# Residual block: gated depthwise convolution, linear recurrence and gated feed-forward network

A Trainium2 kernel in Tile, and a series of changes to it. Each change is traced through the code, then its result is given.

The kernel runs one residual block over 512 tokens. A normalised input is projected by `in_mm` in the sequence given by `ORDER`, feeding a convolution branch (`beside`) and a recurrent branch (`gates`, `recur`, `rg`); both are gated, mixed by a seven-product scheme, normalised again and sent through a feed-forward network. TensorE multiplies high and low parts into six `mm` and two `cv` PSUM banks, ScalarE and VectorE evacuate and split them, GpSimd computes low parts of weights, and the DMA queues stream weights through `raw` and `wsum` tiles. Activations live in [128, 512] SBUF tiles of the tags `long`, `short` and `gate`. Dependencies, semaphores and slot releases are generated by the framework; `issue_after` and `manual_schedule` pin parts of the order.

## The inputs

The reference program's inputs, by name, type and shape:

~~~text
x: float32 [1, 512, 1024]
norm1_g: float32 [1, 1024]
w_in: float32 [1, 1024, 6656]
b_in: float32 [1, 6656]
conv_dw_w: float32 [1, 31, 1024]
conv_dw_b: float32 [1, 1024]
conv_ln_g: float32 [1, 1024]
conv_ln_b: float32 [1, 1024]
conv_w_out: float32 [1, 1024, 1024]
conv_b_out: float32 [1, 1024]
lru_conv_w: float32 [1, 4, 1280]
lru_conv_b: float32 [1, 1280]
lru_wa: float32 [1, 16, 80, 80]
lru_ba: float32 [1, 1280]
lru_wx: float32 [1, 16, 80, 80]
lru_bx: float32 [1, 1280]
lru_lambda: float32 [1, 1280]
lru_w_out: float32 [1, 1280, 1024]
w_mix_out: float32 [1, 1024, 1024]
norm2_g: float32 [1, 1024]
ffn_w1: float32 [1, 1024, 2816]
ffn_w3: float32 [1, 1024, 2816]
ffn_w2: float32 [1, 2816, 1024]
norm_f_g: float32 [1024]
~~~

## The kernel

This version passes the check below. Parts that the changes do not touch are left out, as marked.

~~~python
from contextlib import ExitStack
import concourse.bass as bass
import concourse.tile as tile
from concourse import mybir
from concourse.masks import make_identity
from concourse._compat import with_exitstack
F32 = mybir.dt.float32
F32R = mybir.dt.float32r
AF = mybir.ActivationFunctionType
ALU = mybir.AluOpType
P = 128
T = 512
D = 1024
DC = 1024
DR = 1280
DF = 2816
KC = 31
KL = 4
EPS = 1e-6
LRU_C = 8.0
NH, HB = 16, 80
NT = T // P
ND = D // P
NR = DR // P
NF = DF // P
SLOTS, SHORT, GATES = 59, 5, 6
RAW = 4
HL = 5
AHEAD = 4
WARM = 14
FEW, MANY = 32, 112
LAG = 12
STARTED = ((0, 2, 4), (5, 7, 9, 10))
BEGUN = tuple(k for ks in STARTED for k in ks)
ADDED = tuple(k for k in BEGUN if k)
WIDE = tuple(range(1, 11))
APART = (("b21", 9), ("b21", 10))
SUMS_FROM, SUMS_AHEAD = 7, 3
GATES_AT = 6
SEED_AT = 4
LATE_FIRST, LATE_AHEAD = 4, 2
SUMS_AT, SUMS_STEP, SUMS_LAG, STORE_LAG = 4, 3, 2, 4
ROWS = [
    ("norm1_g", 8), ("lru_lambda", 10), ("b_in", 52), ("lru_ba", 10), ("lru_bx", 10),
    ("conv_dw_b", 8), ("conv_ln_g", 8), ("conv_ln_b", 8), ("conv_b_out", 8), ("lru_conv_b", 10),
    ("norm2_g", 8), ("lru_conv_w", 40), ("conv_dw_w", 248),
]
N_FIRST = 5
def gate_pieces():
    out = []
    for j in range(5):
# ... lines 52 to 54 left out
        for h in heads:
            c0, c1 = max(lo, HB * h), min(hi, HB * (h + 1))
            main.append((c0 - lo, c1 - c0, c0 - lo, c1 - c0, h, c0 - HB * h, c0 - HB * h))
            for r0, r1 in ((HB * h, c0), (c1, HB * (h + 1))):
                if r1 > r0:
                    assert r0 // P == (r1 - 1) // P
                    runs.append((at, r1 - r0, r0 // P, r0 % P))
                    blocks.append((at, r1 - r0, c0 - lo, c1 - c0, h, r0 - HB * h, c0 - HB * h))
                    at += r1 - r0
        assert at == (112 if j % 2 else FEW)
        out.append((main, runs, blocks))
    return out
@with_exitstack
def tile_block(ctx, tc, a, out):
    nc = tc.nc
    pool = lambda name, bufs, **k: ctx.enter_context(tc.tile_pool(name=name, bufs=bufs, **k))
    consts = pool("consts", 1)
    raws = pool("raws", RAW)
    hls = pool("hls", HL)
    wsums = pool("wsums", 2)
    psum = pool("psum", 6, space=bass.MemoryType.PSUM)
    psum2 = pool("psum2", 2, space=bass.MemoryType.PSUM)
    def tiles(tag, bufs):
        p_ = pool(tag, bufs)
        return lambda name, dtype=F32: p_.tile([P, T], dtype, tag=tag, name=name)
    longt, shortt, gatet = tiles("long", SLOTS), tiles("short", SHORT), tiles("gate", GATES)
    def pairt(name, dtype=F32R):
        return longt(f"{name}h", dtype), longt(f"{name}l", dtype)
    def bank(name):
        return psum.tile([P, T], F32, tag="mm", name=name)
    def bank2(name):
        return psum2.tile([P, T], F32, tag="cv", name=name)
    vec, act, pe, pool_e = nc.vector, nc.scalar, nc.tensor, nc.gpsimd
    newest = {}
    def sub(eng, o, x, y):
        return eng.tensor_tensor(out=o, in0=x, in1=y, op=ALU.subtract)
    def split_to(h, l, full, eng, copy=act.copy):
        copy(h, full)
        if eng is vec and "tie" in newest:
            with tc.issue_after(newest["tie"]):
                last = sub(eng, l, full, h.bitcast(F32))
        else:
            last = sub(eng, l, full, h.bitcast(F32))
        if eng is pool_e:
            newest["sub"] = last.ins
        return h, l, last
    def split(name, full, eng, p_=None, copy=act.copy):
        p_ = p_ or pairt(name)
        return split_to(*p_, full, eng, copy)[:2]
    chunks = []
    held = {}
    emitted = [0]
    def wchunk(key, src, kt, cols, where="hl", lo=pool_e, after=None):
        chunks.append((key, src, kt, cols, where, lo, after))
    class Later:
        def tensor_tensor(self, **operands):
            self.operands = operands
    class InHalves:
        def tensor_tensor(self, out, in0, in1, op):
            for cs in (slice(0, T), slice(T, 2 * T)):
                last = pool_e.tensor_tensor(out=out[:, cs], in0=in0[:, cs], in1=in1[:, cs], op=op)
            return last
    def emit_chunk(copy=act.copy, lo_by=None):
# ... lines 118 to 125 left out
        else:
            raw = raws.tile([P, 1024], F32, tag="raw", name=f"raw_{key}")
# ... lines 128 to 140 left out
        elif where != "long":
            hl = hls.tile([P, 2, 1024], F32R, tag="hl", name=f"hl_{key}")
# ... lines 143 to 151 left out
    def emit_to(n, copy=act.copy, lo_by=None):
        while emitted[0] < min(len(chunks), n):
            emit_chunk(copy, lo_by)
    def weights(key, ahead=AHEAD):
        i = next(i for i, c in enumerate(chunks) if c[0] == key)
        emit_to(i + 1 + ahead)
        return held.pop(key)
    w_in = a["w_in"][0].rearrange("(k p) n -> p k n", p=P)
    def w_in_chunk(m):
        wchunk(f"in{m}", w_in[:, :, m * P : (m + 1) * P], ND, P)
    GLU, RX, RG, GA, GB = 0, 16, 26, 36, 44
    pieces = gate_pieces()
    dram = ctx.enter_context(tc.tile_pool(name="dram", bufs=1, space=bass.MemoryType.DRAM))
    both = dram.tile([DR, 2 * HB], F32, tag="both", name="both")
    gate_rows = both.rearrange("r (g n) -> r g n", g=2)
    def load_gates():
      with tc.issue_after(newest["load"]):
        for gi, name in enumerate(("lru_wa", "lru_wx")):
            nc.sync.dma_start(gate_rows[:, gi, :], a[name][0].rearrange("h r n -> (h r) n"))
# ... lines 171 to 173 left out
        def load(raw):
            pool_e.memset(raw[:, :512], 0.0)
            v = gate_view(raw[:, :512])
            for ei, blk in ((0, main), (1, blocks)):
                for r, nr, c, ncol, h, hr, hc in blk:
                    at_ = HB * (h + 8 * (j // 5)) + hr
                    nc.sync.dma_start(v[r : r + nr, :, ei, c : c + ncol], gate_rows[at_ : at_ + nr, :, hc : hc + ncol])
        def below(rv, h):
            if j % 5 % 2 == 0:
                x, y_ = (gate_view(v)[:, :, 1, :] for v in (rv, h))
                vec.tensor_copy(y_[FEW : 2 * FEW], x[:FEW])
                sub(pool_e, y_[2 * FEW : 3 * FEW], x[:FEW], y_[:FEW].bitcast(F32))
        wchunk(f"gate{j}", load, 1, 512, after=below)
    ORDER = """u0 u1 rx0 rx1 gb0 rx2 u2 g0 rx3 gb1 g1 u3 rx4 g2 gb2 r0 r1 u4 g3 rx5 rg0 g4 rx6 rg1 r2 r3 u5 g5 rx7
        gb3 rg2 rx8 g6 rg3 u6 r4 r5 g7 rx9 gb4 rg4 u7 g8 r6 r7 rg5 gb5 g9 rg6 gb6 r8 r9 rg7 gb7 ga0 rg8 ga1 rg9
        ga2 ga3 ga4 ga5 ga6 ga7""".split()
    ORDER = [(t.rstrip("0123456789"), int(t.lstrip("abcdefghijklmnopqrstuvwxyz"))) for t in ORDER]
# ... lines 191 to 205 left out
    class Quartered:
        def __init__(self, name, w, kh, lo, parts=()):
# ... lines 208 to 210 left out
            self.sums = [dram.tile([P, len(kept) * T], F32, tag=f"{name}s_{k}", name=f"{name}s_{k}") for k in range(kh)]
            self.at = {}
            def quarter(n, k):
                if n[0] == "t":
                    return self.sums_at(n, k)
                i, h = int(n[1]) - 1, int(n[2]) - 1
                return w[:, k + kh * i, h * T : (h + 1) * T]
            def chunk(key, of):
                def load(raw_t):
                    for i, q in enumerate(of):
                        nc.sync.dma_start(raw_t[:, i * T : (i + 1) * T], quarter(*q))
                for i, q in enumerate(of):
                    self.at[q] = (f"{name}{key}", i)
                wchunk(f"{name}{key}", load, len(of), T, lo=lo)
# ... lines 225 to 231 left out
        def sums_at(self, n, k, c0=0, c1=T):
            at = T * [n_ for n_ in ("t2", "t1", "t4", "t3") if n_ not in self.parts].index(n)
            return self.sums[k][:, at + c0 : at + c1]
        def order(self):
            return [j for k in range(self.kh) for j in (k, k + self.kh)]
# ... lines 237 to 249 left out
        def make_sums(self, k):
            q = [raws.tile([P, 1024], F32, tag="raw", name=f"{self.name}ws{k}_{i}") for i in range(2)]
# ... lines 252 to 266 left out
    KF = NF // 2
    def f_quarter(n, k, w_, c0, c1):
        c, j = 4 * (int(n[1]) - 1), k + KF * (int(n[2]) - 1)
        return w_[:, c + c0 : c + c1, j * P : (j + 1) * P]
    f_raw = {}
    def f_load(n, k, raw=None):
        if raw is None:
            p_, tag = (wsums, "wsum") if n in ("b12", "b22") else (raws, "raw")
            raw = p_.tile([P, 1024], F32, tag=tag, name=f"raw_f{n}_{k}")
        for i, w_ in enumerate((w1, w3)):
            nc.sync.dma_start(raw[:, i * T : (i + 1) * T].rearrange("p (k n) -> p k n", k=4), f_quarter(n, k, w_, 0, 4))
        f_raw[n, k] = raw
    def f_sum(n, k):
        o, x = {"t1": ("b12", "b11"), "t2": ("b12", "b22"), "t3": ("b11", "t2"), "t4": ("b21", "t2")}[n]
        q, y = f_raw[o, k], f_raw[x, k]
        if n == "t3":
            sub(vec, q, y, q)
        elif n == "t4" and k in ADDED:
            pool_e.dma_start(out=q, in_=y, accum_op=ALU.add)
        else:
            vec.tensor_tensor(out=q, in0=q, in1=y, op=ALU.add)
        f_raw[n, k] = q
# ... lines 289 to 304 left out
        def after(rv, h):
            if n == "t1":
                f_sum("t2", k)
                f_sum("t3", k)
            if n == ("t1" if k in ADDED else "b22") and again:
                f_sum("t4", k)
            elif n == "b21" and not again:
                f_sum("t4", k)
# ... lines 313 to 317 left out
    F_PAIRS = list(range(KF))
    F_ORDER = []
# ... lines 320 to 327 left out
    def make_out_sums():
# ... lines 329 to 331 left out
        while todo or sums_due:
# ... lines 333 to 335 left out
            if todo and n >= SUMS_AT and (n - SUMS_AT) % SUMS_STEP == 0:
                k, c = todo.pop(0)
                raw = wsums.tile([P, 1024], F32, tag="wsum", name=f"ows{k}_{c}")
# ... lines 339 to 344 left out
                def sums(raw=raw, k=k, c=c):
                    q11, q12, q21, q22 = (raw[:, 256 * m : 256 * m + 256] for m in range(4))
                    with tc.issue_after(newest["sub"]):
                        sub(pool_e, q22, q22, q12)
                        sub(pool_e, q12, q12, q11)
                        pool_e.tensor_tensor(out=q11, in0=q22, in1=q11, op=ALU.add)
                        sub(pool_e, q21, q21, q11)
                def store(raw=raw, k=k, c=c):
                    with tc.issue_after(newest["load"]):
                        nc.sync.dma_start(
                            outq.sums[k][:, :].rearrange("p (m n) -> p m n", m=4)[:, :, c : c + 256],
                            raw.rearrange("p (m n) -> p m n", m=4),
                        )
# ... lines 358 to 361 left out
    x2_kept = [[dram.tile([P, T], F32, tag=f"x2k{t}{h}", name=f"x2k{t}{h}") for h in range(2)] for t in range(NT)]
    n_rows = sum(n for _, n in ROWS)
    n_first = sum(n for _, n in ROWS[:N_FIRST])
    par = consts.tile([P, n_rows], F32, name="par")
    starts = (0, ROWS[0][1], n_first)
    def row_at(c):
        b = sum(c >= s_ for s_ in starts) - 1
        return b + (c - starts[b]) // P, (c - starts[b]) % P
# ... lines 370 to 381 left out
    def load_rows(i):
        lo, m, src = parts[i]
        b, r = row_at(lo)
        nc.sync.dma_start(rowt[b][r : r + m, :P], src)
    x_nat = a["x"].rearrange("b (t p) d -> p (b t) d", p=P)
    x_rows = [wsums.tile([P, 2 * T], F32, tag="wsum", name=f"x{t}") for t in range(2)]
    xt = [[v[:, h * T : (h + 1) * T] for h in range(2)] for v in x_rows]
    xt += [[longt(f"x{t}{h}") for h in range(2)] for t in range(2, NT)]
    def load_x(t):
        if t < len(x_rows):
            nc.sync.dma_start(x_rows[t], x_nat[:, t, :])
            return
        for h in range(2):
            nc.sync.dma_start(xt[t][h], x_nat[:, t, h * T : (h + 1) * T])
    eps_t = consts.tile([P, 1], F32, name="eps_t")
    vec.memset(eps_t, EPS)
    warm = consts.tile([P, 1], F32, name="warm")
    act.activation(warm, eps_t, AF.Sqrt)
    ident = consts.tile([P, P], F32, name="ident")
    make_identity(nc, ident)
    ones = consts.tile([P, P], F32, name="ones")
    vec.memset(ones, 1.0)
    onesr = consts.tile([P, P], F32R, name="onesr")
# ... lines 405 to 411 left out
    load_rows(first[0])
    def rows_turned(c0, c1, now=True):
        pt = bank2(f"par_ps{c0}")
        for c in range(c0, c1, P):
            m = min(P, c1 - c)
            pe.transpose(pt[:, c - c0 : c - c0 + m], rowt[row_at(c)[0]][:m, :P], ident[:m, :m])
        if now:
            vec.tensor_copy(par[:, c0:c1], pt[:, : c1 - c0])
        return pt
    def pc(name, i):
        return par[:, col[name] + i : col[name] + i + 1]
    def mm3(ps, ws, xs, lo_behind=0):
        n = 3 * len(ws)
        i = 0
        three = [((wh, xh), (wh, xl), (wl, xh)) for (wh, wl), (xh, xl) in zip(ws, xs)]
        if lo_behind:
            his, los = [q[:2] for q in three], [q[2:] for q in three]
            three = [q for k in range(len(ws) + lo_behind) for q in his[k : k + 1] + los[max(0, k - lo_behind) : max(0, k - lo_behind + 1)]]
        for l, r in (q for qs in three for q in qs):
            pe.matmul(ps, l, r, start=i == 0, stop=i == n - 1)
            i += 1
    def w_tiles(key, kt, ahead=AHEAD):
        h, l = weights(key, ahead)
        return [(h[:, k, :], l[:, k, :]) for k in range(kt)]
    stats = consts.tile([P, 3 * NT, 3], F32, name="stats")
    n_stats = [0]
    def rstd_begin(half, junk):
        i = n_stats[0]
        n_stats[0] += 1
        ss, r = stats[:, i, :2], stats[:, i, 2:3]
        act.activation(junk, half, AF.Square, accum_out=ss[:, 0:1])
        vec.tensor_scalar(out=ss[:, 0:1], in0=ss[:, 0:1], scalar1=1.0 / D, scalar2=EPS, op0=ALU.mult, op1=ALU.add)
        return ss, r
    def rstd_end(begun, half, junk):
        ss, r = begun
        act.activation(junk, half, AF.Square, accum_out=ss[:, 1:2])
        act.activation(r, ss[:, 1:2], AF.Sqrt, scale=1.0 / D, bias=ss[:, 0:1])
        vec.reciprocal(r, r)
        return r
    held_banks = {}
    def turn(ps, rows, hf, t, c):
        src = rows[2 * hf + t][c // 4][:, (c % 4) * P : (c % 4 + 1) * P]
        pe.transpose(ps[:, t * P : (t + 1) * P], src, ident)
    def turn_half(name, rows, gname, dest, hf, bk, some=range(ND), full=None):
        cs = slice(hf * 256, hf * 256 + 256)
        for c in some:
            if c in held_banks:
                ps = held_banks.pop(c)
                turn(ps, rows, hf, 1, c)
            else:
                ps = bk[c % len(bk)](f"{name}{hf}{c}")
                for t in range(2):
                    turn(ps, rows, hf, t, c)
            g = pc(gname, c)
            h, l = (v[:, cs] for v in dest[c])
            if full:
                f = full[c][:, cs]
                newest["half"] = act.activation(f, ps[:, :256], AF.Copy, scale=g).ins
                _, _, last = split_to(h, l, f, vec)
                continue
            if c == 0 and hf == 1:
                vec.tensor_scalar(out=h, in0=ps[:, :256], scalar1=g, scalar2=None, op0=ALU.mult)
            else:
                act.activation(h, ps[:, :256], AF.Copy, scale=g)
            last = vec.scalar_tensor_tensor(out=l, in0=ps[:, :256], scalar=g, in1=h.bitcast(F32), op0=ALU.mult, op1=ALU.subtract)
        return last.ins
    def parts_of(pair_tiles, cs=slice(0, T)):
        return [(h[:, cs], l[:, cs]) for h, l in pair_tiles]
    h1p = [pairt(f"h1{c}") for c in range(ND)]
    def norm1_begin(t):
        junk = [shortt(f"n1j{t}{h}") for h in range(2)]
        return rstd_begin(xt[t][0], junk[0]), junk
    def norm1_sums(t):
        ss, r = stats[:, n_stats[0], :2], stats[:, n_stats[0], 2:3]
        n_stats[0] += 1
        junk = [shortt(f"n1j{t}{h}") for h in range(2)]
        act.activation(junk[0], xt[t][0], AF.Square, accum_out=ss[:, 0:1])
        vec.tensor_tensor_reduce(
# ... lines 490 to 494 left out
    def norm1_scaled(t, h, r, eng=vec):
        v = xt[t][h]
        if eng is vec:
            vec.tensor_scalar(out=v, in0=v, scalar1=r, scalar2=None, op0=ALU.mult)
        else:
            act.activation(v, v, AF.Copy, scale=r)
    def norm1_rows(t, between=None, shared=False, begun=None):
        st, junk = begun or norm1_begin(t)
        if between:
# ... lines 504 to 515 left out
    HALVES = [slice(0, 256), slice(256, 512)]
    EARLY = 1
    LO_BEHIND = (2, ND)
    EARLY_IN = [(GLU + j + 8 * o) for j in range(EARLY) for o in range(2)]
    early = []
    def early_mm(i, hf):
        m = EARLY_IN[i]
        if hf == 0:
            early.append((m, w_tiles(f"in{m}", ND, 0), bank(f"z{m}")))
        _, ws, ps = early[i]
        mm3(ps[:, HALVES[hf]], ws, parts_of(h1p, HALVES[hf]), LO_BEHIND[i] if hf == 0 else 0)
    c4, c8 = (consts.tile([P, NR], F32, name=n) for n in ("c4", "c8"))
    bh = consts.tile([P, 2, NR], F32, name="bh")
    lru_t = consts.tile([P, 3, NR], F32, name="lru_t")
# ... lines 530 to 552 left out
    ET = mybir.EngineType
    with tc.manual_schedule(engines={ET.PE, ET.Activation, ET.DVE, ET.SP}):
        def turned_first(channels):
            for c in channels:
                held_banks[c] = (bank2 if c == 3 else bank)(f"tx0{c}")
                turn(held_banks[c], xt, 0, 0, c)
# ... lines 559 to 598 left out
    def b_in(m):
        return pc("b_in", m)
    ready = {m: ps for m, _, ps in early}
    def in_mm(m):
        if m in ready:
            return ready.pop(m)
        ws = w_tiles(f"in{m}", ND)
        ps = bank(f"z{m}")
        mm3(ps, ws, h1)
        return ps
    u = []
    un = []
    def dw(c, s):
        return pc("conv_dw_w", (KC - 1 - s) * 8 + c)
    def beside():
        tot = None
        for c0 in range(0, 8, 2):
            while len(u) < c0 + 2:
                yield
            cs = (c0, c0 + 1)
            acc = {}
            for c in cs:
                acc[c] = bank2(f"cv{c}")
                act.activation(acc[c], u[c], AF.Identity, scale=dw(c, 0), bias=pc("conv_dw_b", c))
            for s in range(1, KC):
                for c in cs:
                    vec.scalar_tensor_tensor(out=acc[c][:, s:], in0=u[c][:, : T - s], scalar=dw(c, s), in1=acc[c][:, s:], op0=ALU.mult, op1=ALU.add)
                    yield
            for c in cs:
                act.copy(u[c], acc[c])
                yield
        uc = u
        def column_mean(name, tot, scale):
            ps = bank2(f"{name}p")
            for i, v in enumerate(tot):
                pe.matmul(ps, onesr, v, start=i == 0, stop=i == 1)
            act.activation(ps, ps, AF.Copy, scale=scale)
            return ps
        def pause(n):
            for _ in range(n):
                yield
        tot = longt("lnmt")
        vec.tensor_tensor(out=tot, in0=uc[0], in1=uc[1], op=ALU.add)
        for c in range(2, 8):
            yield
            vec.tensor_tensor(out=tot, in0=tot, in1=uc[c], op=ALU.add)
        tot = split("lnms", tot, vec)
        yield from pause(LAG)
        mean = column_mean("lnm", tot, 1.0 / DC)
        yield
        tot = longt("lnvt")
        for c in range(8):
            sub(vec, uc[c], uc[c], mean)
            q = tot if c == 0 else shortt(f"sq{c}")
            act.activation(q, uc[c], AF.Square)
            yield
            if c:
                vec.tensor_tensor(out=tot, in0=tot, in1=q, op=ALU.add)
                yield
        tot = split("lnvs", tot, vec)
        yield from pause(LAG)
        rs = column_mean("lnv", tot, 1.0 / DC)
        act.activation(rs, rs, AF.Sqrt, bias=eps_t)
        vec.reciprocal(rs, rs)
        yield from pause(5)
        for c in range(8):
            vec.tensor_tensor(out=uc[c], in0=uc[c], in1=rs, op=ALU.mult)
            yield
            act.activation(uc[c], uc[c], AF.Silu, scale=pc("conv_ln_g", c), bias=pc("conv_ln_b", c))
            un.append(split(f"un{c}", uc[c], vec))
            yield
    side = beside()
    def run_beside(n):
        for _ in range(n):
            next(side, None)
    def glu(j):
        pv = in_mm(GLU + j)
        run_beside(6 if j > 1 else 0)
        pg = in_mm(GLU + 8 + j)
        sg = shortt(f"sg{j}")
        act.activation(sg, pg, AF.Sigmoid, bias=b_in(GLU + 8 + j))
        uj = longt(f"u{j}")
        vec.scalar_tensor_tensor(out=uj, in0=pv, scalar=b_in(GLU + j), in1=sg, op0=ALU.add, op1=ALU.mult)
        u.append(uj)
        run_beside(6 if j else 0)
    xb, xbp = [], []
    def rx(j):
        ps = in_mm(RX + j)
        act.activation(ps, ps, AF.Identity, bias=b_in(RX + j))
        o = longt(f"xb{j}")
        lw = lambda s: pc("lru_conv_w", (KL - 1 - s) * NR + j)
        act.activation(o, ps, AF.Identity, scale=lw(0), bias=pc("lru_conv_b", j))
        for s in range(1, KL):
            vec.scalar_tensor_tensor(out=o[:, s:], in0=ps[:, : T - s], scalar=lw(s), in1=o[:, s:], op0=ALU.mult, op1=ALU.add)
        xb.append(o)
        p_ = pairt(f"xb{j}")
        split(f"xb{j}", o, vec, p_)
        xbp.append(p_)
        ext_in(j)
    ext = {}
# ... lines 699 to 716 left out
    def gates(j):
# ... lines 718 to 720 left out
        for g in range(2):
# ... lines 722 to 728 left out
            else:
                mms.append((oh[: 3 * FEW], ext[j][0][: 3 * FEW]))
            for k, (l, r) in enumerate(mms):
                pe.matmul(ps, l, r, start=k == 0, stop=k == len(mms) - 1)
            banks.append(ps)
        r_, i_ = banks
        th = gatet(f"th{j}")
        act.activation(th, r_, AF.Tanh, scale=0.5, bias=bh[:, 0, j : j + 1])
        act.activation(i_, i_, AF.Tanh, scale=0.5, bias=bh[:, 1, j : j + 1])
        A = gatet(f"ea{j}")
# ... lines 739 to 746 left out
    def recur(j):
        A, m2 = rec.pop(j)
        mu = bank(f"mu{j}")
        act.activation(mu, m2, AF.Sqrt, scale=-0.25)
        vec.tensor_tensor(out=mu, in0=xb[j], in1=mu, op=ALU.mult)
        vec.tensor_tensor_scan(xb[j], A, mu, 0.0, op0=ALU.mult, op1=ALU.add)
    sgb, sga = [None] * 8, [None] * 8
    def sig(base, j, dest, name):
        ps = in_mm(base + j)
        dest[j] = longt(f"{name}{j}")
        act.activation(dest[j], ps, AF.Sigmoid, bias=b_in(base + j))
    y = []
    def rg(j):
        ps = in_mm(RG + j)
        act.activation(ps, ps, AF.Gelu_apprx_tanh, bias=b_in(RG + j))
        vec.tensor_tensor(out=ps, in0=hs[j], in1=ps, op=ALU.mult)
        y.append(split(f"y{j}", ps, vec))
    sums_steps = make_out_sums()
    for kind, j in ORDER:
# ... lines 766 to 781 left out
        else:
            sig(GA, j, sga, "sga")
            run_beside(8)
    for j in range(8):
# ... lines 786 to 798 left out
    LO, HI = HALVES
    class Sevenfold:
        def __init__(self, q):
            self.q, self.uv, self.ops, self.rest = q, {}, {}, {}
            self.name, self.kh = q.name, q.kh
        def tile(self, j, make):
            k, i = j % self.kh, j // self.kh
            if i == 0:
                self.uv[k] = longt(f"{self.name}u{k}"), longt(f"{self.name}v{k}")
            for dst, cs in zip(self.uv[k], HALVES):
                make(cs, dst[:, HALVES[i]])
            if i and self.name != "o":
                self.pair(k)
        def pair(self, k):
            n = self.name
            if k in self.ops:
                return
            ua, va = self.uv[k]
            u_ = split(f"{n}us{k}", ua, vec)
            s1 = shortt(f"{n}s1{k}")[:, LO]
            add(s1, va[:, LO], va[:, HI])
            sp = longt(f"{n}s1p{k}", F32R)
            split_to(sp[:, LO], sp[:, HI], s1, vec)
            self.ops[k] = u_, sp
            if n != "o" or k < KF - SUMS_FROM:
                self.others(k)
        def others(self, k):
            if k in self.rest:
                return
            ua, va = self.uv[k]
            e = (gatet if self.name == "o" and k < GATES else longt)(f"{self.name}e{k}")
            sub(vec, e[:, HI], ua[:, LO], va[:, LO])
            sub(vec, va[:, LO], va[:, HI], e[:, HI])
            sub(vec, e[:, LO], ua[:, HI], va[:, LO])
            self.rest[k] = e, va
        def product(self, banks, i, x_, w_, start, stop, again=False):
            (xh, xl), (wh, wl) = x_, w_
            ts = slice(i * P, (i + 1) * P)
            for n, (l_, r_) in enumerate(((xh, wh), (xh, wl), (xl, wh))):
                pe.matmul(banks[i], l_[:, ts], r_, start=start and n == 0, stop=stop and n == 2, skip_group_check=again)
        def run(self, sums, begun, end):
            n, kh, get = self.name, self.kh, self.q.get
            quarter = lambda p_, cs: tuple(v[:, cs] for v in p_)
            plus = lambda t, h, b_: add(sums[t][h], b_, sums[t][h])
            late = {}
            def split_late(ks):
                for k in ks:
                    if k < kh and k not in late:
                        self.others(k)
                        e, va = self.rest[k]
                        late[k] = split(f"{n}eb{k}", e, vec), split(f"{n}vb{k}", va, vec)
            r1, r2, r5 = ([bank(f"{n}{r}{i}") for i in range(2)] for r in ("r1", "r2", "r5"))
            for k in range(kh):
                for kk in range(min(kh, k + 1 + SUMS_AHEAD)):
                    self.pair(kk)
                wb21, wb11, wt1 = get(k, "b21", "b11", "t1")
                u_, sp = self.ops[k]
                todo = [(r1, quarter(u_, LO), wb11), (r2, quarter(u_, HI), wb21), (r5, (sp[:, LO], sp[:, HI]), wt1)]
                ends = k == kh - 1
                order = [(r, i) for i in range(2) for r in (0, 1)] + [(2, 0), (2, 1)] if ends else [(r, i) for r in range(3) for i in range(2)]
                for r, i in order:
                    self.product(todo[r][0], i, *todo[r][1:], k == 0, ends)
                    if ends and r == 1:
                        plus(i, 0, r1[i])
                        plus(i, 0, r2[i])
# ... lines 864 to 867 left out
            def second(k, wb22, wt2, wt3):
                split_late(range(k + 1 + LATE_AHEAD))
                e, va = late[k]
                todo = [(r7, quarter(e, HI), wt3), (r1, quarter(va, LO), wt2), (r2, quarter(e, LO), wb22)]
                ends = k == kh - 1
                order = [(r, i) for i in range(2) for r in (1, 2)] + [(0, 0), (0, 1)] if ends else [(r, i) for r in range(3) for i in range(2)]
                for r, i in order:
                    self.product(todo[r][0], i, *todo[r][1:], r != 1 and k == 0, ends, r == 1)
            def third(i, ks, cols=None):
                for dst, cs in cols or [(r1[i], slice(0, T))]:
                    for k in ks:
                        (wh, wl), = get(k, "t4")
                        self.product({i: dst}, i, quarter(late[k][1], HI), (wh[:, cs], wl[:, cs]), False, k == kh - 1, True)
            for k in range(kh - 1):
                second(k, *get(k, "b22", "t2", "t3"))
                if k == 0:
                    for i in range(2):
                        plus(i, 1, r5[i])
                        plus(2 + i, 1, r5[i])
            act.activation(warm, late[LATE_FIRST - 1][1][0][:, :1].bitcast(F32), AF.Sqrt, scale=0.0, bias=eps_t)
            last = get(kh - 1, "b22", "t2", "t3", ahead=AHEAD - 1)
            end(lambda: second(kh - 1, *last), plus, r1, r2, r7, third)
    m7 = Sevenfold(mixq)
    for n, j in enumerate(mixq.order()):
        ws = w_tiles(f"co{j}", ND)
        ps = bank(f"ya{j}")
        mm3(ps, ws, un)
        o = sga[j]
        vec.scalar_tensor_tensor(out=o, in0=ps, scalar=pc("conv_b_out", j), in1=o, op0=ALU.add, op1=ALU.mult)
        m7.tile(j, lambda cs, dst: add(dst, o[:, cs], yb[j][:, cs]))
        if n == 0:
            mixq.make_sums(3)
    x2 = [[longt(f"x2{t}{h}") for h in range(2)] for t in range(NT)]
    for t in range(NT):
        for h in range(2):
            nc.sync.dma_start(x2[t][h], x_nat[:, t, h * T : (h + 1) * T])
    h2p = []
    for c in range(ND):
        if c < ND // 2:
            both_ = longt(f"h2{c}", F32R)
            h2p.append((both_[:, :256], both_[:, 256:]))
        else:
            h2p.append(pairt(f"h2{c}"))
    h2f = [longt(f"hf{c}") for c in range(ND)]
    xs, turned_banks = [], {}
    def turned_first(q):
        for c0 in (4 * q, 4 * q + 1):
            ps = bank(f"th0{c0}")
            for c, cs in zip((c0, c0 + 2), HALVES):
                turned_banks[c] = ps[:, cs]
                for t in range(2):
                    turn(turned_banks[c], xs, 0, t, c)
        for c in range(4 * q, 4 * q + 4):
            g, ps = pc("norm2_g", c), turned_banks[c]
            h, l = (v[:, LO] for v in h2p[c])
            act.activation(h, ps, AF.Copy, scale=g)
            vec.scalar_tensor_tensor(out=l, in0=ps, scalar=g, in1=h.bitcast(F32), op0=ALU.mult, op1=ALU.subtract)
    def full_first(*channels):
        for c in channels:
            act.activation(h2f[c][:, LO], turned_banks[c], AF.Copy, scale=pc("norm2_g", c))
    def mix_end(second, plus, r1, r2, r7, third):
        sc = [[longt(f"xs{t}{h}") for h in range(2)] for t in range(NT)]
        xs.extend(sc)
        begun = [rstd_begin(x2[t][0], sc[t][0]) for t in range(2)]
        def scaled(t, h):
            r = rstd_end(begun[t], x2[t][h], sc[t][h])
            for i in range(2):
                vec.tensor_scalar(out=sc[t][i], in0=x2[t][i], scalar1=r, scalar2=None, op0=ALU.mult)
                nc.sync.dma_start(x2_kept[t][i][:, :], x2[t][i])
        with tc.manual_schedule(engines={ET.PE, ET.Activation, ET.DVE}):
            second()
            plus(0, 1, r1[0])
            plus(0, 1, r2[0])
            plus(2, 1, r1[0])
            plus(1, 1, r1[1])
            plus(1, 1, r2[1])
            plus(3, 1, r1[1])
            for t in range(2):
                scaled(t, 1)
            for i in range(2):
                third(i, range(2))
            for q in range(2):
                turned_first(q)
                full_first(*((1, 3, 4) if q else (0, 2)))
                for i in range(2):
                    third(i, [2 + q])
            for i in range(2):
                plus(2 + i, 1, r7[i])
                plus(2 + i, 0, r7[i])
            begun.append(rstd_begin(x2[2][1], sc[2][1]))
            full_first(6)
            begun.append(rstd_begin(x2[3][1], sc[3][1]))
            full_first(5, 7)
            for i in range(2):
                plus(2 + i, 0, r1[i])
            emit_to(emitted[0] + 1)
            for t in (2, 3):
                scaled(t, 0)
    m7.run(x2, lambda: None, mix_end)
    o7 = Sevenfold(outq)
    f_held = {}
    def f_product(ps, k, x_, w_, again=False, ahead=AHEAD, matrices=range(2)):
        if 0 in matrices:
            f_held[w_, k] = weights(f"f{w_}_{k}", ahead)
        apart = (w_, k) in APART
        for i in matrices:
            h, l = f_held[w_, k][i] if apart else f_held[w_, k]
            for c, (xh, xl) in enumerate(x_):
                for m, (lw, rx_) in enumerate(((h, xh), (h, xl), (l, xh))):
                    pe.matmul(
                        ps[:, HALVES[i]], lw[:, 4 * i * (not apart) + c, :], rx_, start=not (again or i or c or m),
                        stop=bool(i and c == 3 and m == 2), skip_group_check=True,
                    )
    def f_wide(banks, k, x_, both_, w_, again=False):
        h, l = weights(f"f{w_}_{k}")
        for i, ps in enumerate(banks):
            for c, (xh, _) in enumerate(x_):
                pe.matmul(ps, h[:, 4 * i + c, :], both_[c], start=c == 0 and not again, stop=False, skip_group_check=True)
                pe.matmul(ps[:, LO], l[:, 4 * i + c, :], xh, start=False, stop=c == 3, skip_group_check=True)
    kept, opened = {}, {}
    a11, a12 = (parts_of(h2p[4 * i : 4 * i + 4], HALVES[0]) for i in range(2))
    def begin(k, ahead=AHEAD):
        opened[k] = bank(f"fr_{k}")
        f_product(opened[k], k, a11, "b11", ahead=ahead)
        kept[k] = longt(f"keep{k}")
        newest["kept"] = act.copy(kept[k], opened[k]).ins
        o7.uv[k] = [longt(f"ou{k}"), None]
    def go_on(k, ahead=AHEAD, matrices=range(2)):
        f_product(opened[k], k, a12, "b21", True, ahead, matrices)
    for k in STARTED[0]:
        begin(k, 0)
    go_on(STARTED[0][0], 0)
    emit_to(emitted[0] + 3)
    f_in = {n: [] for n in ("a22", "s1", "s2", "s3", "s4")}
    f_in["a11"], f_in["a12"] = a11, a12
    def turned_last(c):
        ps = (bank2 if c < ND // 2 else bank)(f"th1{c}")
        for t in range(2):
            turn(ps, xs, 1, t, c)
        f = h2f[c][:, HI]
        newest["half"] = act.activation(f, ps[:, :256], AF.Copy, scale=pc("norm2_g", c)).ins
        if c >= ND // 2:
            h, l = (v[:, HI] for v in h2p[c])
            split_to(h, l, f, vec)
    def f_inputs(k):
        a1, a2 = h2f[k], h2f[k + 4]
        g = [longt(f"hs{k}_{i}") for i in range(2)]
        s1, s2, s3, s4 = (v[:, cs] for v in g for cs in HALVES)
        sub(vec, s1, a2[:, HI], a1[:, HI])
        sub(vec, s3, a1[:, LO], a1[:, HI])
        for o, x, y in ((s2, s3, a2[:, HI]), (s4, a2[:, LO], s2)):
            newest["s"] = vec.scalar_tensor_tensor(out=o, in0=x, scalar=-1.0, in1=y, op0=ALU.mult, op1=ALU.subtract).ins
        s12, s34 = [split(f"hs{k}_{i}", v, vec) for i, v in enumerate(g)]
        for n, p_, cs in (
            ("a22", h2p[k + 4], HI), ("s1", s12, LO), ("s2", s12, HI), ("s3", s34, LO), ("s4", s34, HI),
        ):
            f_in[n].append(tuple(v[:, cs] for v in p_))
    with tc.manual_schedule(engines={ET.PE}):
        for q in range(4):
            for c in (q, q + 4):
                turned_last(c)
            go_on(STARTED[0][1 + q // 2], 0, [q % 2])
# ... lines 1030 to 1034 left out
    def f_out(c, dst, sign=1.0):
        s_ = shortt("sl")
        act.activation(s_[:, LO], c[:, LO], AF.Silu, scale=sign)
        vec.scalar_tensor_tensor(out=dst, in0=c[:, HI], scalar=sign, in1=s_[:, LO], op0=ALU.mult, op1=ALU.mult)
    def f_out_first(k):
        f_out(opened[k], o7.uv[k][0][:, LO])
    for k in STARTED[0]:
        with tc.issue_after(newest["half"]):
            f_out_first(k)
    with tc.manual_schedule(engines={ET.PE}):
        for n, k in enumerate(STARTED[1]):
            begin(k, 0)
            with tc.issue_after(newest["kept"]):
                if n < 2:
                    f_inputs(2 + n)
                with tc.issue_after(newest["s"]):
                    emit_to(emitted[0] + 1 + (n == len(STARTED[1]) - 1))
        for n, k in enumerate(STARTED[1]):
            go_on(k, AHEAD - (n > 1))
            if n:
                f_out_first(STARTED[1][n - 1])
    s1_both, s4_both = ([longt(f"{n}b{c}", F32R) for c in range(4)] for n in ("s1", "s4"))
    def side_by_side(both_, parts_):
        for cs, v in zip(HALVES, parts_):
            pool_e.dma_start(both_[:, cs].bitcast(F32), v.bitcast(F32))
    for both_, parts_ in zip(s1_both, f_in["s1"]):
        side_by_side(both_, parts_)
    seven = {}
    def one_tile(name, k, wide):
        o = shortt(f"{name}_{k}")
        for cs, ps in zip(HALVES, wide):
            act.copy(o[:, cs], ps[:, LO])
            add(o[:, cs], ps[:, HI], o[:, cs])
        return o
    def ffn_product(n, k):
        b_ = seven.setdefault(k, {})
        x_ = {"b11": "a11", "b21": "a12", "b22": "s4", "t1": "s1", "t2": "s2", "t3": "s3", "t4": "a22"}[n]
        r = {"b11": "a", "b21": "b", "b22": "a", "t1": "e", "t2": "a", "t3": "c", "t4": "c"}[n]
        if n == "b22" and k in WIDE:
            f_wide(b_["e"], k, f_in[x_], s4_both, n, True)
            sb = one_tile("sb", k, b_["e"])
            add(sb, b_["us"], sb)
            f_out(sb, o7.uv[k][0][:, HI], -1.0)
            return
        if n == "t1" and k:
            wide = b_["e"] = [bank2(f"fe{i}_{k}") for i in range(2)]
            f_wide(wide, k, f_in[x_], s1_both, n)
            b_["se"] = one_tile("se", k, wide)
            return
        if n in ("b11", "t1"):
            b_[r] = (bank2 if r == "e" else bank)(f"f{r}_{k}")
        if n == "t2" and k in BEGUN:
            b_[r] = bank(f"f{r}_{k}")
            with tc.issue_after(newest["kept"]):
                act.copy(b_[r], kept[k])
        ps = b_[r]
        f_product(ps, k, f_in[x_], n, n not in ("b11", "t1"))
        if n == "t2" and k in WIDE:
            b_["us"] = shortt(f"us_{k}")
            act.copy(b_["us"], ps)
            b_["c"] = ps
        elif n in ("b11", "t2"):
            new = b_["b" if n == "b11" else "c"] = bank(f"f{n}_{k}")
            act.copy(new, ps)
            if n == "b11":
                o7.uv[k] = [longt(f"ou{k}"), None]
        elif n == "t1":
            b_["se"] = shortt(f"se_{k}")
            act.copy(b_["se"], ps)
        elif n == "b22":
            add(ps, ps, b_["se"])
        elif n == "t3":
            newest["added"] = add(b_["se"], ps, b_["se"]).ins
        if n not in ("b11", "t1", "t2"):
            i, cs = {"b21": (0, LO), "b22": (0, HI), "t3": (1, HI), "t4": (1, LO)}[n]
            if o7.uv[k][i] is None:
                o7.uv[k][i] = longt(f"ov{k}")
            f_out(b_["se"] if n == "t3" else ps, o7.uv[k][i][:, cs], -1.0 if n in ("b22", "t3") else 1.0)
        if n == "t4" and k >= SUMS_FROM:
            o7.pair(k - SUMS_FROM)
    with tc.manual_schedule(engines={ET.PE}):
        for n, k in F_ORDER:
            ffn_product(n, k)
            if (n, k) == ("t1", 0):
                f_out_first(STARTED[1][-1])
                for both_, parts_ in zip(s4_both, f_in["s4"]):
                    side_by_side(both_, parts_)
    x2 = [[longt(f"x2b{t}{h}") for h in range(2)] for t in range(NT)]
    gf = pairt("gf", F32)
    o_nat = out.rearrange("b (t p) d -> p (b t) d", p=P)
    def loads():
        for t in range(NT):
            for h in range(2):
                nc.sync.dma_start(x2[t][h], x2_kept[t][h][:, :])
        for h in range(2):
            nc.sync.dma_start(gf[h], a["norm_f_g"][h * T : (h + 1) * T].partition_broadcast(P))
    def finish_begin(t):
        o = [longt(f"of{t}{i}") for i in range(2)]
        jk = [bank(f"jk{t}{i}") for i in range(2)]
        begun = rstd_begin(x2[t][1], jk[0])
        vec.tensor_tensor(out=o[1], in0=x2[t][1], in1=gf[1], op=ALU.mult)
        return o, jk[1], begun
    def finish(t, o, jk, begun, first):
        r = rstd_end(begun, first, jk)
        vec.scalar_tensor_tensor(out=o[0], in0=first, scalar=r, in1=gf[0], op0=ALU.mult, op1=ALU.mult)
        vec.tensor_scalar(out=o[1], in0=o[1], scalar1=r, scalar2=None, op0=ALU.mult)
        for i in (0, 1):
            nc.sync.dma_start(o_nat[:, t, i * T : (i + 1) * T], o[i])
# ... lines 1143 to 1182 left out
_INS = [
# ... lines 1184 to 1188 left out
_OUTS = [((1, T, D), "float32")]
def kernel(**inputs):
# ... lines 1191 to 1197 left out
    for name in _INS:
        arr = _np.ascontiguousarray(inputs[name])
        arrays[f"in_{name}_dram"] = arr
        args[name] = nc.dram_tensor(f"in_{name}_dram", arr.shape, _mybir.dt.from_np(arr.dtype), kind="ExternalInput").ap()
    outs = [
        nc.dram_tensor(f"out_{i}_dram", shape, _mybir.dt.from_np(_np.dtype(dtype)), kind="ExternalOutput").ap()
# ... lines 1204 to 1210 left out
~~~

## The check

Each version is built for the chip and then run in the instruction-level simulator with its race detector on. The run must end, and the outputs must be finite and agree with the reference within bounds. A version can fail by a data race (a PSUM bank conflict among them), a semaphore race, a deadlock, NaN or inf, wrong values, a read of memory that it has not written, or a refusal by the build. The simulator fills memory that was never written with NaN and refuses most reads of bytes that still belong to an earlier tile. Tile gives a tile its slot at its first write; tiles of one tag take their slots in the order in which the code first writes them, while other ready work may be reordered; a deadlock over slots is found when the kernel is built.

## Change 1, to the kernel above

~~~diff
--- before.py
+++ after.py
@@ -23,7 +23,7 @@
 ND = D // P
 NR = DR // P
 NF = DF // P
-SLOTS, SHORT, GATES = 59, 5, 6
+SLOTS, TWINS, SHORT, GATES = 40, 8, 5, 6
 RAW = 4
 HL = 5
 AHEAD = 4
~~~

The change lowers `SLOTS`, the number of buffers of the `long` tag, from 59 to 40 and defines `TWINS`, which nothing reads. Two things are to be checked: whether the `long` tiles live together in the `ORDER` loop, `h1p`, `u`, `xb` and `y` among them, fit 40 slots, and whether those live from `mix_end` through `f_inputs`, with `xs`, `h2p` and `h2f`, do too.

`h1p` is eight `pairt` pairs, 16 `long` tiles, and `in_mm` multiplies by them down to `ga7`, the last entry of `ORDER`. Up to `gb7` the loop adds eight `u`, eight `sgb` and, in `rg0` to `rg7`, 16 `y` tiles. `beside` gives up a `u` only for an `un` pair. `sgb` gates `yb` as `sga` gates `ya`, and that projection, in lines left out, sums all ten (`NR`) `y` pairs.

At `rx8` the tag carries 16 + 6 + 4 + 6 tiles plus `xb4` to `xb8`, 37 of 40, and that call's pair is still to come. With every `xb` gone, 48 are owed by `gb7`. A waiting tile stops all later ones of its tag. Each later `u`, `rx`, `gb`, `rg` or `ga` call, such as `u6`, `rx9` and `gb4`, keeps an `mm` bank until its `long` tile comes, and at least six of them stand before `ga7`; the six banks run out, so `ga7` never frees `h1p`, and `y9` never comes to free `y` and `sgb`.

Through `mix_end`, the last 4 `x2`, 8 `xs`, 12 `h2p`, 8 `h2f`, 4 `late` and 4 `t4` tiles make 40. A second shortage, 45 at `s1_both`, lies behind the loop and is never reached.

Verdict: it deadlocks.

Result: the version deadlocked.

~~~text
DeadlockException: Deadlock detected!
Tile xb8h_1857 (needed by I-1859, InstTensorCopy from kernel.py::92) is waiting for a slot of tag 'long' of pool 'long' (bufs=40); all of that tag's slots are held by ext7_1499, ext8h_1721, ext8l_1722, h10h_152, h10l_153, h11h_154, h11l_155, h12h_156, h12l_157, h13h_158, h13l_159, h14h_160, h14l_161, h15h_162, h15l_163, h16h_164, h16l_165, h17h_166, h17l_167, sgb0_688, sgb1_945, sgb2_1182, sgb3_1760, u0_462, u1_538, u2_823, u3_1060, u4_1283, u5_1634, xb4_1103, xb5_1358, xb6_1486, xb7_1710, xb8_1852, y0h_1408, y0l_1409, y1h_1540, y1l_1541, y2h_1804, y2l_1805.
Tile z30_2176 (needed by I-2177, InstMatmult from kernel.py::431) is waiting for a slot of tag 'mm' of pool 'psum' (bufs=6); all of that tag's slots are held by g7_0_2054, g7_1_2059, z25_2080, z29_1917, z48_2135, z6_1962.
[cut]
~~~

## Change 2, to the kernel above

This one passes the check and is taken as given; a later change starts from it.

~~~diff
--- before.py
+++ after.py
@@ -23,7 +23,7 @@
 ND = D // P
 NR = DR // P
 NF = DF // P
-SLOTS, SHORT, GATES = 59, 5, 6
+SLOTS, TWINS, SHORT, GATES = 43, 8, 5, 6
 RAW = 4
 HL = 5
 AHEAD = 4
@@ -33,7 +33,7 @@
 STARTED = ((0, 2, 4), (5, 7, 9, 10))
 BEGUN = tuple(k for ks in STARTED for k in ks)
 ADDED = tuple(k for k in BEGUN if k)
-WIDE = tuple(range(1, 11))
+WIDE = tuple(range(11))
 APART = (("b21", 9), ("b21", 10))
 SUMS_FROM, SUMS_AHEAD = 7, 3
 GATES_AT = 6
@@ -78,6 +78,10 @@
         p_ = pool(tag, bufs)
         return lambda name, dtype=F32: p_.tile([P, T], dtype, tag=tag, name=name)
     longt, shortt, gatet = tiles("long", SLOTS), tiles("short", SHORT), tiles("gate", GATES)
+    twins = pool("twin", TWINS)
+    def twint(name, dtype=F32R):
+        v = twins.tile([P, 2, T], dtype, tag="twin", name=name)
+        return v[:, 0, :], v[:, 1, :], v
     def pairt(name, dtype=F32R):
         return longt(f"{name}h", dtype), longt(f"{name}l", dtype)
     def bank(name):
@@ -477,7 +481,7 @@
         return last.ins
     def parts_of(pair_tiles, cs=slice(0, T)):
         return [(h[:, cs], l[:, cs]) for h, l in pair_tiles]
-    h1p = [pairt(f"h1{c}") for c in range(ND)]
+    h1p = [twint(f"h1{c}")[:2] for c in range(ND)]
     def norm1_begin(t):
         junk = [shortt(f"n1j{t}{h}") for h in range(2)]
         return rstd_begin(xt[t][0], junk[0]), junk
@@ -665,7 +669,7 @@
             vec.tensor_tensor(out=uc[c], in0=uc[c], in1=rs, op=ALU.mult)
             yield
             act.activation(uc[c], uc[c], AF.Silu, scale=pc("conv_ln_g", c), bias=pc("conv_ln_b", c))
-            un.append(split(f"un{c}", uc[c], vec))
+            un.append(split(f"un{c}", uc[c], vec, twint(f"un{c}")[:2]))
             yield
     side = beside()
     def run_beside(n):
@@ -753,7 +757,7 @@
     sgb, sga = [None] * 8, [None] * 8
     def sig(base, j, dest, name):
         ps = in_mm(base + j)
-        dest[j] = longt(f"{name}{j}")
+        dest[j] = (gatet if base == GA and j >= 8 - GATES else longt)(f"{name}{j}")
         act.activation(dest[j], ps, AF.Sigmoid, bias=b_in(base + j))
     y = []
     def rg(j):
@@ -846,7 +850,8 @@
                     if k < kh and k not in late:
                         self.others(k)
                         e, va = self.rest[k]
-                        late[k] = split(f"{n}eb{k}", e, vec), split(f"{n}vb{k}", va, vec)
+                        p_ = twint if n == "mx" else pairt
+                        late[k] = split(None, e, vec, p_(f"{n}eb{k}")[:2]), split(None, va, vec, p_(f"{n}vb{k}")[:2])
             r1, r2, r5 = ([bank(f"{n}{r}{i}") for i in range(2)] for r in ("r1", "r2", "r5"))
             for k in range(kh):
                 for kk in range(min(kh, k + 1 + SUMS_AHEAD)):
@@ -908,7 +913,7 @@
             h2p.append((both_[:, :256], both_[:, 256:]))
         else:
             h2p.append(pairt(f"h2{c}"))
-    h2f = [longt(f"hf{c}") for c in range(ND)]
+    h2f = [(gatet if c < GATES else longt)(f"hf{c}") for c in range(ND)]
     xs, turned_banks = [], {}
     def turned_first(q):
         for c0 in (4 * q, 4 * q + 1):
@@ -982,7 +987,7 @@
         h, l = weights(f"f{w_}_{k}")
         for i, ps in enumerate(banks):
             for c, (xh, _) in enumerate(x_):
-                pe.matmul(ps, h[:, 4 * i + c, :], both_[c], start=c == 0 and not again, stop=False, skip_group_check=True)
+                pe.matmul(ps.rearrange("p (m n) -> p m n", m=2), h[:, 4 * i + c, :], both_[c], start=c == 0 and not again, stop=False, skip_group_check=True)
                 pe.matmul(ps[:, LO], l[:, 4 * i + c, :], xh, start=False, stop=c == 3, skip_group_check=True)
     kept, opened = {}, {}
     a11, a12 = (parts_of(h2p[4 * i : 4 * i + 4], HALVES[0]) for i in range(2))
@@ -998,6 +1003,7 @@
         begin(k, 0)
     go_on(STARTED[0][0], 0)
     emit_to(emitted[0] + 3)
+    f_both = {"t1": [], "b22": []}
     f_in = {n: [] for n in ("a22", "s1", "s2", "s3", "s4")}
     f_in["a11"], f_in["a12"] = a11, a12
     def turned_last(c):
@@ -1017,7 +1023,10 @@
         sub(vec, s3, a1[:, LO], a1[:, HI])
         for o, x, y in ((s2, s3, a2[:, HI]), (s4, a2[:, LO], s2)):
             newest["s"] = vec.scalar_tensor_tensor(out=o, in0=x, scalar=-1.0, in1=y, op0=ALU.mult, op1=ALU.subtract).ins
-        s12, s34 = [split(f"hs{k}_{i}", v, vec) for i, v in enumerate(g)]
+        both_ = [twint(f"hs{k}_{i}") for i in range(2)]
+        s12, s34 = [split(None, v, vec, p_[:2]) for v, p_ in zip(g, both_)]
+        f_both["t1"].append(both_[0][2][:, :, LO])
+        f_both["b22"].append(both_[1][2][:, :, HI])
         for n, p_, cs in (
             ("a22", h2p[k + 4], HI), ("s1", s12, LO), ("s2", s12, HI), ("s3", s34, LO), ("s4", s34, HI),
         ):
@@ -1053,12 +1062,6 @@
             go_on(k, AHEAD - (n > 1))
             if n:
                 f_out_first(STARTED[1][n - 1])
-    s1_both, s4_both = ([longt(f"{n}b{c}", F32R) for c in range(4)] for n in ("s1", "s4"))
-    def side_by_side(both_, parts_):
-        for cs, v in zip(HALVES, parts_):
-            pool_e.dma_start(both_[:, cs].bitcast(F32), v.bitcast(F32))
-    for both_, parts_ in zip(s1_both, f_in["s1"]):
-        side_by_side(both_, parts_)
     seven = {}
     def one_tile(name, k, wide):
         o = shortt(f"{name}_{k}")
@@ -1071,14 +1074,14 @@
         x_ = {"b11": "a11", "b21": "a12", "b22": "s4", "t1": "s1", "t2": "s2", "t3": "s3", "t4": "a22"}[n]
         r = {"b11": "a", "b21": "b", "b22": "a", "t1": "e", "t2": "a", "t3": "c", "t4": "c"}[n]
         if n == "b22" and k in WIDE:
-            f_wide(b_["e"], k, f_in[x_], s4_both, n, True)
+            f_wide(b_["e"], k, f_in[x_], f_both[n], n, True)
             sb = one_tile("sb", k, b_["e"])
             add(sb, b_["us"], sb)
             f_out(sb, o7.uv[k][0][:, HI], -1.0)
             return
-        if n == "t1" and k:
+        if n == "t1" and k in WIDE:
             wide = b_["e"] = [bank2(f"fe{i}_{k}") for i in range(2)]
-            f_wide(wide, k, f_in[x_], s1_both, n)
+            f_wide(wide, k, f_in[x_], f_both[n], n)
             b_["se"] = one_tile("se", k, wide)
             return
         if n in ("b11", "t1"):
@@ -1117,8 +1120,6 @@
             ffn_product(n, k)
             if (n, k) == ("t1", 0):
                 f_out_first(STARTED[1][-1])
-                for both_, parts_ in zip(s4_both, f_in["s4"]):
-                    side_by_side(both_, parts_)
     x2 = [[longt(f"x2b{t}{h}") for h in range(2)] for t in range(NT)]
     gf = pairt("gf", F32)
     o_nat = out.rearrange("b (t p) d -> p (b t) d", p=P)
~~~

## Change 3, to the kernel above

~~~diff
--- before.py
+++ after.py
@@ -23,7 +23,7 @@
 ND = D // P
 NR = DR // P
 NF = DF // P
-SLOTS, SHORT, GATES = 59, 5, 6
+SLOTS, TWINS, SHORT, GATES = 43, 8, 5, 6
 RAW = 4
 HL = 5
 AHEAD = 4
~~~

The change reduces the `long` tag from 59 slots to 43 and introduces the constant `TWINS`, with no pool using it. Two things are to be checked: whether `h1p` and the tiles made in the `ORDER` loop can proceed within 43 slots until `h1p` is last read, and whether `late`, `x2`, `xs`, `h2p` and `h2f` leave every later first write a slot that gets released.

`in_mm` reads `h1p`'s 16 `long` tiles for every projection not in `ready`, and `ORDER` ends with `ga7`, so the 16 stay until then. When `u6` is due, `u0` to `u5`, four `sgb`, the eight `y` tiles of `rg0` to `rg3` and `xb4` to `xb8` bring the tag to 39; the `xb8` pair that `g8` has yet to read makes 41 of 43.

What stays grows from there. By `gb7` it is 16 + 8 `u` + 8 `sgb` + 16 `y` = 48 with no `xb` counted. A `u` goes only when an `un` pair, two more `long` tiles, is written; `sgb` and `y` wait for `yb`, a sum over ten `y` pairs ending at `rg9`. The first tile without a slot holds back every later one. Each `u`, `rx`, `gb`, `rg` or `ga` call held back, such as `u6`, `rx9`, `gb4`, `rg4` and `u7`, keeps an `mm` bank until its `long` tile comes, and at least six of them stand before `ga7`; so `ga7` has no bank, and `h1p` is not released: the circle is closed.

Later, `h2p` 12, `hs` 16, `kept` 7, six written `ou` and `s1_both` 4 are 45 in code order, a second shortage that the loop precedes.

Verdict: it deadlocks.

Result: the version deadlocked.

~~~text
DeadlockException: Deadlock detected!
Tile u6_2025 (needed by I-2026, InstTensorScalarPtr from kernel.py::681) is waiting for a slot of tag 'long' of pool 'long' (bufs=43); all of that tag's slots are held by ext8h_1721, ext8l_1722, ext9_1864, h10h_152, h10l_153, h11h_154, h11l_155, h12h_156, h12l_157, h13h_158, h13l_159, h14h_160, h14l_161, h15h_162, h15l_163, h16h_164, h16l_165, h17h_166, h17l_167, sgb0_688, sgb1_945, sgb2_1182, sgb3_1760, u0_462, u1_538, u2_823, u3_1060, u4_1283, u5_1634, xb5_1358, xb6_1486, xb7_1710, xb8_1852, xb8h_1857, xb8l_1858, y0h_1408, y0l_1409, y1h_1540, y1l_1541, y2h_1804, y2l_1805, y3h_1944, y3l_1945.
[cut]
~~~

## Change 4, on top of change 2

~~~diff
--- before.py
+++ after.py
@@ -850,8 +850,7 @@
                     if k < kh and k not in late:
                         self.others(k)
                         e, va = self.rest[k]
-                        p_ = twint if n == "mx" else pairt
-                        late[k] = split(None, e, vec, p_(f"{n}eb{k}")[:2]), split(None, va, vec, p_(f"{n}vb{k}")[:2])
+                        late[k] = split(f"{n}eb{k}", e, vec), split(f"{n}vb{k}", va, vec)
             r1, r2, r5 = ([bank(f"{n}{r}{i}") for i in range(2)] for r in ("r1", "r2", "r5"))
             for k in range(kh):
                 for kk in range(min(kh, k + 1 + SUMS_AHEAD)):
@@ -913,7 +912,7 @@
             h2p.append((both_[:, :256], both_[:, 256:]))
         else:
             h2p.append(pairt(f"h2{c}"))
-    h2f = [(gatet if c < GATES else longt)(f"hf{c}") for c in range(ND)]
+    h2f = [longt(f"hf{c}") for c in range(ND)]
     xs, turned_banks = [], {}
     def turned_first(q):
         for c0 in (4 * q, 4 * q + 1):
~~~

The change returns the mix product's `late` splits from `twin` to `long` through `split`'s default `pairt`, and puts all of `h2f` in `long`, with `SLOTS` still 43. Two things are to be checked: whether `late`, `x2`, `xs`, `h2p`, `h2f` and the `m7.uv` tiles fit 43 `long` slots through `mix_end`, and whether `hs` finds `twin` slots once `un` is read.

After the fourth `pair` call the mix product keeps `u_` (8 tiles), `sp` (4), `e` (4), `va` (4) and the 16 tiles of the `t1` and `t4` pairs in `parts`; each `ua` has had its last read in `others`. `x2` adds 8, so 44 in code order: the last `x2` tile may have to wait until the first products have read their `u_`, `sp` and `t1`. Each `late[k]` takes four `long` tiles and then frees its `e` and `va`; it stands behind the products of `k`, which end the reads of two `u_`, one `sp` and two `t1` tiles, so the first split sees 44 - 5 + 4 = 43 and the later ones fewer. In `mix_end`, `second()` ends the reads of the `e` splits and `third(i, range(2))` those of the first two `va` splits, both before `turned_first(q)`. After that the last 4 `x2`, 8 `xs`, 4 remaining `va` split tiles, their 4 `t4` tiles, 12 `h2p` and 8 `h2f` make 40. In the loop over `turned_last`, 8 `h2f`, 12 `h2p`, 3 `kept` and at most 8 `xs` are 31, which leaves 12 for the two `g` tiles of each `f_inputs` call, gone after their split. Only the 44 exceeds 43, and the products that bring it down need no `long` tile.

The eight `un` tiles have their last reader, `mm3(ps, ws, un)`, before `m7.run`, which empties `twin`. The eight `hs` tiles, two for each `f_inputs` call, then fill its eight slots, and no later line asks for another. Every first write follows a release it does not itself hold up.

Verdict: it passes the check.

Result: the version passed the check.

## Change 5, on top of change 4

~~~diff
--- before.py
+++ after.py
@@ -23,7 +23,7 @@
 ND = D // P
 NR = DR // P
 NF = DF // P
-SLOTS, TWINS, SHORT, GATES = 43, 8, 5, 6
+SLOTS, TWINS, SHORT, GATES = 40, 8, 5, 6
 RAW = 4
 HL = 5
 AHEAD = 4
@@ -481,7 +481,7 @@
         return last.ins
     def parts_of(pair_tiles, cs=slice(0, T)):
         return [(h[:, cs], l[:, cs]) for h, l in pair_tiles]
-    h1p = [twint(f"h1{c}")[:2] for c in range(ND)]
+    h1p = [pairt(f"h1{c}") for c in range(ND)]
     def norm1_begin(t):
         junk = [shortt(f"n1j{t}{h}") for h in range(2)]
         return rstd_begin(xt[t][0], junk[0]), junk
@@ -669,7 +669,7 @@
             vec.tensor_tensor(out=uc[c], in0=uc[c], in1=rs, op=ALU.mult)
             yield
             act.activation(uc[c], uc[c], AF.Silu, scale=pc("conv_ln_g", c), bias=pc("conv_ln_b", c))
-            un.append(split(f"un{c}", uc[c], vec, twint(f"un{c}")[:2]))
+            un.append(split(f"un{c}", uc[c], vec))
             yield
     side = beside()
     def run_beside(n):
@@ -757,7 +757,7 @@
     sgb, sga = [None] * 8, [None] * 8
     def sig(base, j, dest, name):
         ps = in_mm(base + j)
-        dest[j] = (gatet if base == GA and j >= 8 - GATES else longt)(f"{name}{j}")
+        dest[j] = longt(f"{name}{j}")
         act.activation(dest[j], ps, AF.Sigmoid, bias=b_in(base + j))
     y = []
     def rg(j):
~~~

The change moves `h1p`, `un` and all of `sga` back to `long`, lowers `SLOTS` from 43 to 40, and leaves `twin` to `hs`. Two things are to be checked: whether `h1p` and the `ORDER` loop's `long` tiles fit 40 slots until `h1p` is last read, and whether `late`, `x2`, `h2p` and `h2f` fit 40 slots through `mix_end`.

`h1p = [pairt(f"h1{c}") for c in range(ND)]` puts 16 tiles into `long`, and `in_mm` needs them until `ga7` closes `ORDER`. At `rx8` six `u`, four `sgb`, six `y` and `xb4` to `xb8` stand beside them: 37 of 40, before that call's `pairt(f"xb{j}")`.

By `gb7` the lasting tiles alone are 16 + 8 + 8 + 16 = 48. `un` is back in `long`, so a `u` is exchanged for two tiles, and `sgb` and the `y` pairs serve `yb`, which sums ten `y` pairs and so needs `rg9`. Once 40 are taken, the next `long` tile waits and everything after it in the tag waits too. With all of `sga` in `long`, each later `u`, `rx`, `gb`, `rg` or `ga` call, such as `u6`, `rx9` and `gb4`, holds an `mm` bank until its `long` tile comes, and at least six of them stand before `ga7`. `ga7` gets no bank, `h1p` keeps its 16 slots, and nothing can move.

The `mix_end` stretch would likely fit: `u_`, `sp`, `e`, `va`, `x2` and the `t1` and `t4` tiles are 44, which the first products, needing no `long` tile, bring down to 24, the four `late` splits raise that to 34, and the last 4 `x2`, 8 `xs`, 4 `late`, 4 `t4`, 12 `h2p` and 8 `h2f` make 40. The loop stops first.

Verdict: it deadlocks.

Result: the version deadlocked.

~~~text
DeadlockException: Deadlock detected!
Tile xb8h_1860 (needed by I-1862, InstTensorCopy from kernel.py::96) is waiting for a slot of tag 'long' of pool 'long' (bufs=40); all of that tag's slots are held by ext7_1502, ext8h_1724, ext8l_1725, h10h_155, h10l_156, h11h_157, h11l_158, h12h_159, h12l_160, h13h_161, h13l_162, h14h_163, h14l_164, h15h_165, h15l_166, h16h_167, h16l_168, h17h_169, h17l_170, sgb0_691, sgb1_948, sgb2_1185, sgb3_1763, u0_465, u1_541, u2_826, u3_1063, u4_1286, u5_1637, xb4_1106, xb5_1361, xb6_1489, xb7_1713, xb8_1855, y0h_1411, y0l_1412, y1h_1543, y1l_1544, y2h_1807, y2l_1808.
Tile z30_2179 (needed by I-2180, InstMatmult from kernel.py::435) is waiting for a slot of tag 'mm' of pool 'psum' (bufs=6); all of that tag's slots are held by g7_0_2057, g7_1_2062, z25_2083, z29_1920, z48_2138, z6_1965.
[cut]
~~~
